# S5 and gated linear recurrence block followed by a product-key expert layer

A Trainium2 kernel in raw Bass, and a series of changes to it. Each change is traced through the code, then its result is given.

The first phase runs 1024 prompt and 8 sample tokens in three chunks of 344. SP streams weights through a four-slot ring, PE projects, and ACT and DVE form the recurrences before the sum goes to `x2_dram`. The second phase takes eight prompt tiles of 128 tokens and eight heads each: PE scores the keys, DVE picks sixteen experts, Pool gathers their `u` and `v` rows into eight-slot rings, DVE forms dot products, ACT applies the gelu, and PE accumulates into `PV`. `final` normalises `PV` into the single buffer `yo`, which SP stores; the sample tokens follow as a ninth, smaller tile. Counting semaphores order the engines and DMAs, and `dve.drain()` orders dependent vector instructions.

## The inputs

The reference program's inputs, by name, type and shape:

~~~text
x_prompt: float32 [1, 1024, 1024]
x_sample: float32 [8, 1, 1024]
state_s5_re: float32 [1, 8, 32, 64]
state_s5_im: float32 [1, 8, 32, 64]
state_lru_h: float32 [1, 8, 512]
state_conv: float32 [1, 8, 3, 512]
w_in: float32 [1, 1024, 3584]
s5_lam_re: float32 [1, 32, 64]
s5_lam_im: float32 [1, 32, 64]
s5_log_dt: float32 [1, 32]
s5_b_re: float32 [1, 32, 64, 16]
s5_b_im: float32 [1, 32, 64, 16]
s5_c_re: float32 [1, 32, 16, 64]
s5_c_im: float32 [1, 32, 16, 64]
s5_d: float32 [1, 512]
s5_w_glu: float32 [1, 512, 512]
s5_b_glu: float32 [1, 512]
conv_w: float32 [1, 4, 512]
conv_b: float32 [1, 512]
lru_w_a: float32 [1, 8, 64, 64]
lru_b_a: float32 [1, 8, 64]
lru_w_x: float32 [1, 8, 64, 64]
lru_b_x: float32 [1, 8, 64]
lru_lam: float32 [1, 8, 64]
w_proj_a: float32 [1, 512, 1024]
w_proj_b: float32 [1, 512, 1024]
w_out: float32 [1, 1024, 1024]
norm_mix: float32 [1, 1024]
norm_ffn: float32 [1, 1024]
peer_w_q: float32 [1, 1024, 2048]
peer_keys: float32 [1, 8, 2, 128, 128]
peer_u: float32 [1, 16384, 1024]
peer_v: float32 [1, 16384, 1024]
norm_final: float32 [1024]
~~~

## The kernel

This version passes the check below. Parts that the changes do not touch are left out, as marked.

~~~python
from contextlib import ExitStack
import numpy as np
import concourse.bass as bass
from concourse import mybir
F32 = mybir.dt.float32
U32 = mybir.dt.uint32
I32 = mybir.dt.int32
ALU = mybir.AluOpType
ACT = mybir.ActivationFunctionType
AX = mybir.AxisListType.X
P = 128
D = 1024
KT = D // P
SEQ = 1024
NS = 8
TOK = SEQ + NS
CH = 3
N = TOK // CH
NP_LAST = N - NS
EPS = 1e-6
DB = 512
QT = DB // P
SJ = 16
CONV = 4
HEADS = 8
TOPK = 16
NKEY = 128
RING = 4
SLOTS = 28 + 4 + 8 + 8
ROWS = [(0, 128), (128, 128), (256, N - 256)]
XROWS = 9 * P
NEG = -3.0e38
U_XL, U_U, U_YL, U_GATE, U_GA, U_GB, U_GLU, U_MIX, U_OUT, UNITS = 0, 4, 8, 12, 20, 28, 36, 40, 48, 56
EVACS = 40
def slot_unit(l):
    return l if l < 12 else l + 8
class Arena:
    def __init__(self, tensor, at=0):
        self.tensor, self.at = tensor, at
    def take(self, *dims, dt=F32):
        n = int(np.prod(dims))
        v = self.tensor[:, self.at:self.at + n]
        self.at += n
        if dt != F32:
            v = v.bitcast(dt)
        if len(dims) == 2:
            v = v.rearrange("p (a b) -> p a b", a=dims[0])
        elif len(dims) == 3:
            v = v.rearrange("p (a b c) -> p a b c", a=dims[0], b=dims[1])
        return v
def build(nc, i_, o_):
    with ExitStack() as ctx:
        ARENA = 52600
        arena = ctx.enter_context(nc.sbuf_tensor("arena", [P, ARENA], F32))
        psum = ctx.enter_context(nc.psum_tensor("psum", [P, 8, 512], F32))
        x2_dram = nc.dram_tensor("x2_scratch", (XROWS, D), F32, kind="Internal").ap()
        idx_dram = nc.dram_tensor("idx_scratch", (NS, P), U32, kind="Internal").ap()
        g_dram = nc.dram_tensor("g_scratch", (NS, P), F32, kind="Internal").ap()
        hn_dram = nc.dram_tensor("hn_scratch", (NS, D), F32, kind="Internal").ap()
        def sem(name):
            return ctx.enter_context(nc.semaphore(name))
        T = Arena(arena)
# ... lines 63 to 111 left out
        S = Arena(arena, 2 * SJ * N)
        lre, lim, ldt, th = (S.take(SJ) for _ in range(4))
        e0, e1, e2, e3, e4, e5 = (S.take(SJ) for _ in range(6))
        fre, fim = S.take(SJ), S.take(SJ)
        ei = S.take(SJ, dt=I32)
        TA, TB = 22, 16
        NT = TA + TB
# ... lines 119 to 124 left out
        W = Arena(arena, lru_at - 3 * QT * N)
# ... lines 126 to 131 left out
        HJ = SJ // 4
        big, big2 = W.take(HJ, TA * TB), W.take(HJ, TA * TB)
        assert W.at <= lru_at + 3 * QT * N
        R = Arena(arena)
# ... lines 136 to 153 left out
        cd2 = R.take(256)
        oh = R.take(2, 16, 16)
        sv = R.take(2, 16)
        ct = R.take(16)
        esh = R.take(16)
        en = R.take(16)
        esum = R.take(1)
        ersum = R.take(1)
        gn, gc = R.take(16), R.take(16)
        si = R.take(2, 16, dt=U32)
        pos = R.take(16, dt=U32)
        ab = R.take(2, 16, dt=U32)
        iab = R.take(2, 16)
        idxn = R.take(16, dt=U32)
        idxc = [R.take(16, dt=U32) for _ in range(2)]
        iota = R.take(16)
        acc = R.take(2, 4)
        ac = R.take(2, 4)
        wt = R.take(2, 4)
        ss, rt = R.take(1), R.take(1)
        ss2, rt2 = R.take(1), R.take(1)
        i8 = R.take(TOPK, HEADS, dt=U32)
        g8 = R.take(TOPK, HEADS)
        iS = R.take(HEADS, dt=U32)
        gS, accS, acS, wS = (R.take(HEADS) for _ in range(4))
        mk, mk2 = R.take(NS), R.take(NS)
        w8 = R.take(HEADS, NS)
        PEER_TOP = R.at
        IDENT_AT = lru_at + 3 * QT * N + RING * D + N
# ... lines 183 to 206 left out
        bu_ok = sem("bu_ok")
        bu_read = sem("bu_read")
        h_ok = sem("h_ok")
        y_mm = sem("y_mm")
        y_ok = sem("y_ok")
        z_ok = sem("z_ok")
        a_ok = sem("a_ok")
# ... lines 214 to 223 left out
        ms2_ok = sem("ms2_ok")
        rt2_ok = sem("rt2_ok")
        hn_ok = sem("hn_ok")
        tr_ok = sem("tr_ok")
        hnT_ok = sem("hnT_ok")
        hnc_ok = sem("hnc_ok")
        q_mm, q_ev = sem("q_mm"), sem("q_ev")
        t_mm, t_ev = sem("t_mm"), sem("t_ev")
        s_mm, s_ev = sem("s_mm"), sem("s_ev")
        cs_ok, exp_ok = sem("cs_ok"), sem("exp_ok")
        g_ok = sem("g_ok")
        idx_ok = sem("idx_ok")
        idx_taken = sem("idx_taken")
        pool_at = sem("pool_at")
        dve_at = sem("dve_at")
        u_in = [sem(f"u_in{k}") for k in range(8)]
        v_in = [sem(f"v_in{k}") for k in range(8)]
        u_free = sem("u_free")
        v_free = sem("v_free")
        gelu_ok = sem("gelu_ok")
        w_ok = sem("w_ok")
        dg_ok = sem("dg_ok")
        pv_ok = sem("pv_ok")
        fs_ok, fm_ok, fr_ok = sem("fs_ok"), sem("fm_ok"), sem("fr_ok")
        yo_ok = sem("yo_ok")
        yo_free = sem("yo_free")
        y_out = sem("y_out")
        i8_ok, sc_out, sc_in = sem("i8_ok"), sem("sc_out"), sem("sc_in")
        w8_ok = sem("w8_ok")
        B = psum[:, 2:6, :]
        PB = [psum[:, 0, :], psum[:, 1, :]]
        YB = [psum[:, 6, :], psum[:, 7, :]]
        OUTB = [[psum[:, 0, :], psum[:, 1, :]], [psum[:, 6, :], psum[:, 7, :]], [psum[:, 2, :], psum[:, 3, :]]]
        PV = psum[:, 0:2, :]
        PQ, PT, PSC = psum[:, 2, 0:256], psum[:, 3, 0:256], psum[:, 4, 0:256]
        PX = psum[:, 6:8, :]
        block = ctx.enter_context(nc.Block())
        @block.sync
        def _(sp):
            sp.dma_start(xT, i_["xT"][:, :, 0:N]).then_inc(x_in, 16)
            weights = [i_["w_in"][m] for m in range(28)] + [i_["w_glu"][m] for m in range(4)] \
                + [i_["w_ab"][m] for m in range(8)] + [i_["w_out"][m] for m in range(8)]
            def load_weights(l, c):
                width = weights[l].shape[1]
                sp.dma_start(ring[:, l % RING, 0:width], weights[l]).then_inc(slot_in[l % RING], 16)
# ... lines 269 to 278 left out
            def chunk(c, last):
# ... lines 280 to 291 left out
                if last:
                    sp.wait_ge(y_mm, SJ * CH)
                    for h in range(HEADS):
                        sp.dma_start(wq[:, :, 256 * h:256 * h + 256], i_["w_q"][:, :, 256 * h:256 * h + 256]).then_inc(wq_in[h], 16)
# ... lines 296 to 299 left out
                for tt, (r0, rn) in enumerate(ROWS):
                    sp.wait_ge(x2_ok, 6 * c + 2 * tt + 2)
                    sp.dma_start(x2_dram[bass.ds(c * N + r0, rn), :], x_tok[0:rn, tt, :]).then_inc(x2_out, 16)
            with sp.Fori(0, CH - 1) as c:
                chunk(c, False)
            chunk(CH - 1, True)
            sp.dma_start(o_["s5_s"], hS).then_inc(st_out, 16)
            sp.dma_start(o_["s5_p"], carr).then_inc(st_out, 16)
            sp.dma_start(o_["lru_p"], lcar).then_inc(st_out, 16)
            sp.dma_start(o_["lru_s"], slru).then_inc(st_out, 16)
            sp.dma_start(o_["conv_p"], xl[:, :, NP_LAST:NP_LAST + 3]).then_inc(st_out, 16)
            sp.dma_start(o_["conv_s"][:, :, 0:2, :], sconv[:, :, 1:3, :]).then_inc(st_out, 16)
            sp.dma_start(o_["conv_s"][:, :, 2, :], xl[:, :, 3 + NP_LAST:3 + N]).then_inc(st_out, 16)
            sp.wait_ge(x2_out, 16 + 48 * CH)
            sp.wait_ge(st_out, 16 * 7)
            sp.dma_start(keys, i_["keys"]).then_inc(pk_in, 16)
            sp.dma_start(nffn, i_["norm_ffn"].partition_broadcast(P)).then_inc(pk_in, 16)
            sp.dma_start(nfin, i_["norm_final"].partition_broadcast(P)).then_inc(pk_in, 16)
            sp.dma_start(x2n, x2_dram[0:P, :]).then_inc(x2n_in, 16)
            sp.sem_inc(yo_free, 1)
            with sp.Fori(0, SEQ // P) as i:
                sp.wait_ge(x2n_free, i + 1)
                sp.wait_ge(hn_ok, i + 1)
                sp.dma_start(x2n, x2_dram[bass.ds((i + 1) * P, P), :]).then_inc(x2n_in, 16)
                sp.wait_ge(yo_ok, i + 2)
                sp.dma_start(o_["y_prompt"][bass.ds(i * P, P), :], yo).then_inc(y_out, 16)
                sp.wait_ge(y_out, 16 * (i + 1))
                sp.sem_inc(yo_free, 1)
            sp.wait_ge(i8_ok, 1)
            sp.dma_start(idx_dram, i8[0:NS].rearrange("p k h -> p (k h)")).then_inc(sc_out, 16)
            sp.dma_start(g_dram, g8[0:NS].rearrange("p k h -> p (k h)")).then_inc(sc_out, 16)
            sp.dma_start(hn_dram, hnn[0:NS, :]).then_inc(sc_out, 16)
            sp.wait_ge(sc_out, 48)
            sp.dma_start(iS, idx_dram.rearrange("t (k h) -> (t k) h", h=HEADS)).then_inc(sc_in, 16)
            sp.dma_start(gS, g_dram.rearrange("t (k h) -> (t k) h", h=HEADS)).then_inc(sc_in, 16)
            for t in range(NS):
                sp.dma_start(hnc[16 * t:16 * t + 16, :], hn_dram[t].partition_broadcast(16)).then_inc(sc_in, 16)
            sp.wait_ge(yo_ok, SEQ // P + 2)
            sp.dma_start(o_["y_sample"], yo[0:NS, :]).then_inc(y_out, 16)
            sp.wait_ge(y_out, 16 * (SEQ // P + 1))
        @block.gpsimd
        def _(pool):
            pool.memset(ident, 0.0).then_inc(cz, 1)
            pool.memset(ones, 1.0).then_inc(const_ok, 1)
            pool.memset(xl[:, :, 0:CONV - 1], 0.0).then_inc(halo_ok, 1)
            pool.wait_ge(cz, 1)
            pool.affine_select(out=ident, in_=ident, compare_op=ALU.not_equal, fill=1.0, base=0,
                               pattern=[[-1, P]], channel_multiplier=1).then_inc(const_ok, 1)
            pool.iota(tau[:, 0:TA], [[TB, TA]], base=0, channel_multiplier=0,
                      allow_small_or_imprecise_dtypes=True).then_inc(const_ok, 1)
            pool.iota(tau[:, TA:NT], [[1, TB]], base=1, channel_multiplier=0,
                      allow_small_or_imprecise_dtypes=True).then_inc(const_ok, 1)
            pool.wait_ge(x2_out, 16 + 48 * CH)
            pool.wait_ge(st_out, 16 * 7)
            pool.iota(iota, [[1, 16]], base=0, channel_multiplier=0,
                      allow_small_or_imprecise_dtypes=True).then_inc(p_const, 1)
            pool.iota(mk, [[-16, NS]], base=0, channel_multiplier=1,
                      allow_small_or_imprecise_dtypes=True).then_inc(p_const, 1)
            def step(H, idxc):
                pool.wait_ge(idx_ok, H + 1)
                pool.sem_inc(pool_at, 1)
                pool.tensor_copy(idxc, idxn).then_inc(idx_taken, 1)
                pool.wait_ge(idx_taken, H + 1)
                pool.sem_inc(pool_at, 1)
                for b in range(4):
                    pool.wait_ge(u_free, 4 * H + b + 1)
                    pool.sem_inc(pool_at, 1)
                    for k in range(4 * b, 4 * b + 4):
                        pool.indirect_dma_start(uring[:, k % 8, :], None, i_["u"],
                                                bass.IndirectOffsetOnAxis(idxc[:, k:k + 1], 0)).then_inc(u_in[k % 8], 16)
                    pool.wait_ge(v_free, 4 * H + b + 1)
                    pool.sem_inc(pool_at, 1)
                    for k in range(4 * b, 4 * b + 4):
                        pool.indirect_dma_start(vring[:, k % 8, :], None, i_["v"],
                                                bass.IndirectOffsetOnAxis(idxc[:, k:k + 1], 0)).then_inc(v_in[k % 8], 16)
            with pool.Fori(0, SEQ // P * HEADS // 2) as pair:
                step(2 * pair, idxc[0])
                step(2 * pair + 1, idxc[1])
            pool.wait_ge(sc_in, 16 * (2 + NS))
            HH = SEQ // P * HEADS
            pool.wait_ge(u_free, 4 * HH + 2)
            for h in range(HEADS):
                pool.indirect_dma_start(uring[:, h, :], None, i_["u"],
                                        bass.IndirectOffsetOnAxis(iS[:, h:h + 1], 0)).then_inc(u_in[h], 16)
            pool.wait_ge(v_free, 4 * HH + 2)
            for h in range(HEADS):
                pool.indirect_dma_start(vring[:, h, :], None, i_["v"],
                                        bass.IndirectOffsetOnAxis(iS[:, h:h + 1], 0)).then_inc(v_in[h], 16)
        @block.scalar
        def _(act):
            def af(out, in_, f, **kw):
                return nc.scalar.activation(out, in_, f, **kw)
            def norm(c):
                act.wait_ge(x_in, 16 * (c + 1))
                act.wait_ge(mix_ok, KT * c)
                af(ga, xT, ACT.Square).then_inc(sq_ok, 1)
                act.wait_ge(ms_ok, c + 1)
                af(rstd, rstd, ACT.Sqrt).then_inc(rt_ok, 1)
# ... lines 398 to 404 left out
            def chunk(c, last):
# ... lines 406 to 430 left out
                for q in range(QT):
                    act.wait_ge(y_ok, QT * c + q + 1)
                    af(yS[:, q, :], yS[:, q, :], ACT.Gelu_apprx_tanh).then_inc(z_ok, 1)
                for q in range(QT):
                    act.wait_ge(unit, UNITS * c + U_GLU + q + 1)
                    af(rT[:, q, :], PB[q % 2][:, 0:N], ACT.Sigmoid, bias=bglu[:, q:q + 1]).then_inc(evac, 1)
            with act.Fori(0, CH - 1) as c:
                chunk(c, False)
                norm(c + 1)
            chunk(CH - 1, True)
            def score(H, h):
                act.wait_ge(q_mm, H + 1)
                af(qS, PQ, ACT.Copy).then_inc(q_ev, 1)
                act.wait_ge(t_mm, H + 1)
                af(qT.rearrange("p a b -> p (a b)"), PT, ACT.Copy).then_inc(t_ev, 1)
                act.wait_ge(s_mm, H + 1)
                af(sS.rearrange("p a b -> p (a b)"), PSC, ACT.Copy).then_inc(s_ev, 1)
            def soft(H):
                act.wait_ge(cs_ok, H + 1)
                af(en, esh, ACT.Exp, accum_out=esum).then_inc(exp_ok, 1)
            def prologue(i):
                act.wait_ge(x2n_in, 16 * (i + 1))
                act.wait_ge(hnc_ok, i)
                act.wait_ge(tr_ok, i)
                af(hnn, x2n, ACT.Square, accum_out=ss).then_inc(sq2_ok, 1)
                act.wait_ge(ms2_ok, i + 1)
                af(rt, ss, ACT.Sqrt).then_inc(rt2_ok, 1)
                act.wait_ge(tr_ok, i + 1)
                af(hnT.rearrange("p a b -> p (a b)"), PX.rearrange("p a b -> p (a b)"), ACT.Copy).then_inc(hnT_ok, 1)
            def step(H, soft_next=True):
                score(H + 1, None)
                for b in range(4):
                    act.wait_ge(u_free, 4 * H + b + 3)
                    af(ac[:, b % 2, :], acc[:, b % 2, :], ACT.Gelu_apprx_tanh).then_inc(gelu_ok, 1)
                    act.wait_ge(w_ok, 4 * H + b + 1)
                    act.wait_ge(v_free, 4 * H + b + 1)
                    for k in range(4):
                        ins = af(dg[:, 4 * (b % 2) + k, :], ident, ACT.Copy, scale=wt[:, b % 2, k:k + 1])
                    ins.then_inc(dg_ok, 1)
                    if b == 0:
                        soft(H + 1)
            def final(i, rows):
                if rows == P:
                    act.wait_ge(v_free, 4 * HEADS * (i + 1) + 2)
                else:
                    act.wait_ge(pv_ok, 1)
                act.wait_ge(yo_free, i + 1)
                af(yo[0:rows], PV[0:rows].rearrange("p a b -> p (a b)"), ACT.Square, accum_out=ss2[0:rows]).then_inc(fs_ok, 1)
                act.wait_ge(fm_ok, i + 1)
                af(rt2[0:rows], ss2[0:rows], ACT.Sqrt).then_inc(fr_ok, 1)
            act.wait_ge(x2_out, 16 + 48 * CH)
            act.wait_ge(st_out, 16 * 7)
            act.wait_ge(pk_in, 48)
            act.wait_ge(const_ok, 4)
            act.wait_ge(mix_ok, KT * CH)
            prologue(0)
            score(0, 0)
            soft(0)
            with act.Fori(0, SEQ // P) as i:
                act.wait_ge(u_free, 32 * i + 2)
                act.wait_ge(hn_ok, i + 1)
                af(hnc, hnn, ACT.Copy).then_inc(hnc_ok, 1)
                with act.Fori(0, HEADS - 1) as h:
                    step(i * HEADS + h)
                prologue(i + 1)
                step(i * HEADS + HEADS - 1)
                final(i, P)
            HH = SEQ // P * HEADS
# ... lines 499 to 502 left out
            af(acS, accS, ACT.Gelu_apprx_tanh).then_inc(gelu_ok, 1)
            final(SEQ // P, NS)
        @block.vector
        def _(dve):
            V = nc.vector
            def tt(out, a, b, op, *incs):
                ins = V.tensor_tensor(out, a, b, op)
                return ins
            def ts(out, a, s1, s2=None, op0=ALU.mult, op1=ALU.add):
                if s2 is None:
                    return V.tensor_scalar(out, a, s1, None, op0)
                return V.tensor_scalar(out, a, s1, s2, op0, op1)
            def chain(*steps):
                for f in steps:
                    f()
                    dve.drain()
            def norm(c):
                if isinstance(c, int):
                    dve.wait_ge(par_in, 16 * 12)
                dve.wait_ge(ss_ok, c + 1)
                ts(rstd, YB[0][:, 0:N], 1.0 / D, EPS).then_inc(ms_ok, 1)
                dve.wait_ge(rt_ok, c + 1)
                V.reciprocal(rstd, rstd)
                dve.drain()
                for k in range(KT):
                    V.scalar_tensor_tensor(out=hT[:, k], in0=xT[:, k], scalar=nmix[:, k:k + 1], in1=rstd,
                                           op0=ALU.mult, op1=ALU.mult).then_inc(hT_ok, 1)
# ... lines 530 to 537 left out
            MAGIC = 12582912.0
            chain(
                lambda: ts(e0, ldt, -87.0, 88.0, ALU.max, ALU.min),
                lambda: ts(e1, e0, 1.4426950408889634, MAGIC, ALU.mult, ALU.add),
                lambda: ts(e1, e1, MAGIC, None, ALU.subtract),
# ... lines 543 to 557 left out
            chain(
                lambda: ts(zl[2], lam, -1.0),
                lambda: tt(zl[3], lam, zl[2], ALU.min),
                lambda: V.tensor_copy(zl[0], zl[3]),
                lambda: ts(zl[5], zl[2], 0.0, None, ALU.max),
            )
            dve.sem_inc(set_a, 1)
            def bt3(a):
                return a.unsqueeze(2).to_broadcast([P, SJ, NT])
# ... lines 567 to 569 left out
            chain(
# ... lines 571 to 585 left out
                lambda: tt(q1, q1, q2, ALU.add),
                lambda: ts(q0, q0, -3.1415925, 3.1415925, ALU.max, ALU.min),
                lambda: ts(q1, q1, -3.1415925, 3.1415925, ALU.max, ALU.min),
            )
            dve.sem_inc(set_a, 1)
            dve.wait_ge(set_b, 1)
            chain(
# ... lines 593 to 629 left out
            def over(a, n):
                return a.unsqueeze(2).to_broadcast([P, SJ, n])
# ... lines 632 to 640 left out
            dve.drain()
            dve.sem_inc(bp_ok, 1)
            for part, (x, y, op) in enumerate(((0, 1, ALU.subtract), (1, 0, ALU.add))):
                w0, w1 = b0[:, :, 0:NS], b1[:, :, 0:NS]
# ... lines 645 to 659 left out
                def small(part, axis, js=js):
                    v = sc[:, part, js, 0:TA] if axis == 0 else sc[:, part, js, TA:NT]
                    return v.unsqueeze(3 if axis == 0 else 2).to_broadcast([P, HJ, TA, TB])
# ... lines 663 to 673 left out
            dve.drain()
            dve.sem_inc(bp_ok, 1)
            def two(a):
                return a.unsqueeze(1).to_broadcast([P, 2, N])
            def conv(c, q, last):
# ... lines 679 to 686 left out
                if last:
                    V.scalar_tensor_tensor(out=xc[:, q, NP_LAST:N], in0=xl[:, q, 3 + NP_LAST:3 + N],
                                           scalar=convw3[:, q:q + 1], in1=cSmp[:, q], op0=ALU.mult, op1=ALU.add)
                    dve.drain()
                dve.sem_inc(conv_ok, 1)
            def s5(c, j, last):
                even = 2 * (j % 2)
# ... lines 694 to 697 left out
                tt(rc, bu, two(cosT[:, j]), ALU.mult)
                if last:
                    tt(hS[:, :, j], pre[:, :, j], bu[:, :, NP_LAST:N], ALU.add)
                tt(rs, bu, two(sinT[:, j]), ALU.mult).then_inc(bu_read, 1)
                dve.drain()
                tt(rv[:, 0], rc[:, 0], rs[:, 1], ALU.add)
                tt(rv[:, 1], rc[:, 1], rs[:, 0], ALU.subtract)
                dve.drain()
                m = mag[:, j:j + 1].to_broadcast([P, n])
                for part in range(2):
                    V.tensor_tensor_scan(rg[:, part, 0:n], m, rv[:, part, 0:n], carr[:, part, j:j + 1], ALU.mult, ALU.add)
                dve.drain()
                tt(rc[:, :, 0:n], rg[:, :, 0:n], cosT[:, j, 0:n].unsqueeze(1).to_broadcast([P, 2, n]), ALU.mult)
                tt(rs[:, :, 0:n], rg[:, :, 0:n], sinT[:, j, 0:n].unsqueeze(1).to_broadcast([P, 2, n]), ALU.mult)
                dve.drain()
                if j >= 3:
                    dve.wait_ge(y_mm, SJ * c + j - 2)
                tt(h[:, 0, 0:n], rc[:, 0, 0:n], rs[:, 1, 0:n], ALU.subtract)
                tt(h[:, 1, 0:n], rc[:, 1, 0:n], rs[:, 0, 0:n], ALU.add)
                dve.drain()
                if last:
                    V.tensor_copy(h[:, :, n:N], hS[:, :, j])
                V.tensor_copy(carr[:, :, j:j + 1], h[:, :, n - 1:n])
                dve.drain()
                dve.sem_inc(h_ok, 1)
            def lru(c, q, last):
                n = NP_LAST if last else N
                if q == 0:
                    dve.wait_ge(tanh_ok, c + 1)
                r, s, i, a = rT[:, q], sT[:, q], iT[:, q], aT[:, q]
                ts(r, r, 1.0, None, ALU.add)
# ... lines 729 to 747 left out
                dve.drain()
                dve.sem_inc(lru_ok, 1)
            def y_tile(c, q):
                dve.wait_ge(y_mm, SJ * c + 4 * q + 4)
                V.scalar_tensor_tensor(out=yS[:, q], in0=uS[:, q], scalar=dskip[:, q:q + 1], in1=YB[q % 2][:, 0:N],
                                       op0=ALU.mult, op1=ALU.add).then_inc(y_ok, 1)
            def chunk(c, last):
                for q in range(QT):
# ... lines 756 to 779 left out
                dve.wait_ge(tok_in, 48 * (c + 1))
                for t, (r0, rn) in enumerate(ROWS):
                    for half in range(2):
                        v = x_tok[0:rn, t, 512 * half:512 * half + 512]
                        tt(v, OUTB[t][half][0:rn], v, ALU.add).then_inc(x2_ok, 1)
            with dve.Fori(0, CH - 1) as c:
                chunk(c, False)
                norm(c + 1)
            chunk(CH - 1, True)
            dve.wait_ge(x2_out, 16 + 48 * CH)
            dve.wait_ge(st_out, 16 * 7)
            dve.wait_ge(p_const, 2)
            dve.wait_ge(pk_in, 48)
            dve.sem_inc(u_free, 2)
            dve.sem_inc(yo_ok, 1)
            ts(mk2, mk, 0.0, None, ALU.is_ge)
            ts(mk, mk, 16.0, None, ALU.is_lt)
            dve.drain()
            tt(mk2, mk2, mk, ALU.mult)
            dve.drain()
            def topk(H):
                dve.wait_ge(s_ev, H + 1)
                dve.sem_inc(dve_at, 1)
                for s in range(2):
                    V.max(sv[:, s, 0:8], sS[:, s])
                dve.drain()
                for s in range(2):
                    V.max_index(si[:, s, 0:8], sv[:, s, 0:8], sS[:, s])
                    V.match_replace(sM[:, s], sv[:, s, 0:8], sS[:, s], NEG)
                dve.drain()
                for s in range(2):
                    V.max(sv[:, s, 8:16], sM[:, s])
                dve.drain()
                for s in range(2):
                    V.max_index(si[:, s, 8:16], sv[:, s, 8:16], sM[:, s])
                tt(cd, sv[:, 0].unsqueeze(2).to_broadcast([P, 16, 16]),
                   sv[:, 1].unsqueeze(1).to_broadcast([P, 16, 16]), ALU.add)
                dve.drain()
                cf = cd.rearrange("p a b -> p (a b)")
                V.max(ct[:, 0:8], cf)
                dve.drain()
                V.max_index(pos[:, 0:8], ct[:, 0:8], cf)
                V.match_replace(cd2, ct[:, 0:8], cf, NEG)
                dve.drain()
                V.max(ct[:, 8:16], cd2)
                dve.drain()
                V.max_index(pos[:, 8:16], ct[:, 8:16], cd2)
                ts(esh, ct, ct[:, 0:1], None, ALU.subtract).then_inc(cs_ok, 1)
                dve.drain()
                ts(ab[:, 0], pos, 4, None, ALU.logical_shift_right)
                ts(ab[:, 1], pos, 15, None, ALU.bitwise_and)
                dve.drain()
                for s in range(2):
                    tt(oh[:, s], ab[:, s].unsqueeze(2).to_broadcast([P, 16, 16]),
                       iota.unsqueeze(1).to_broadcast([P, 16, 16]), ALU.is_equal)
                dve.drain()
                for s in range(2):
                    tt(oh[:, s], oh[:, s], si[:, s].unsqueeze(1).to_broadcast([P, 16, 16]), ALU.mult)
                dve.drain()
                V.reduce_sum(iab, oh, AX)
                dve.drain()
                dve.wait_ge(idx_taken, H)
                V.scalar_tensor_tensor(out=idxn, in0=iab[:, 0], scalar=float(NKEY), in1=iab[:, 1],
                                       op0=ALU.mult, op1=ALU.add).then_inc(idx_ok, 1)
            def softmax(H):
                dve.wait_ge(exp_ok, H + 1)
                V.reciprocal(ersum, esum)
                dve.drain()
                ts(gn, en, ersum[:, 0:1])
                dve.drain()
            def prologue(i):
                dve.wait_ge(sq2_ok, i + 1)
                ts(ss, ss, 1.0 / D, EPS).then_inc(ms2_ok, 1)
                dve.wait_ge(rt2_ok, i + 1)
                V.reciprocal(rt, rt)
                dve.drain()
                V.scalar_tensor_tensor(out=hnn, in0=x2n, scalar=rt[:, 0:1], in1=nffn,
                                       op0=ALU.mult, op1=ALU.mult).then_inc(hn_ok, 1)
            def dots(H, b):
                for k in range(4 * b, 4 * b + 4):
                    dve.wait_ge(u_in[k % 8], 16 * (2 * H + k // 8 + 1))
                    u = uring[:, k % 8, :]
                    ins = V.tensor_tensor_reduce(out=u, in0=u, in1=hnc, scale=1.0, scalar=0.0, op0=ALU.mult,
                                                 op1=ALU.add, accum_out=acc[:, b % 2, k % 4:k % 4 + 1])
                ins.then_inc(u_free, 1)
            def weights(H, b):
                dve.wait_ge(gelu_ok, 4 * H + b + 1)
                tt(wt[:, b % 2], ac[:, b % 2], gc[:, 4 * b:4 * b + 4], ALU.mult).then_inc(w_ok, 1)
            def step(H):
                dve.drain()
                V.tensor_copy(gc, gn)
                dve.drain()
                dots(H, 0)
                weights(H, 0)
                topk(H + 1)
                dots(H, 1)
                weights(H, 1)
                softmax(H + 1)
                for b in (2, 3):
                    dots(H, b)
                    weights(H, b)
            def final(i, rows):
                dve.wait_ge(fs_ok, i + 1)
                ts(ss2[0:rows], ss2[0:rows], 1.0 / D, EPS).then_inc(fm_ok, 1)
                dve.wait_ge(fr_ok, i + 1)
                V.reciprocal(rt2[0:rows], rt2[0:rows])
                dve.drain()
                V.scalar_tensor_tensor(out=yo[0:rows], in0=PV[0:rows].rearrange("p a b -> p (a b)"),
                                       scalar=rt2[0:rows, 0:1], in1=nfin[0:rows],
                                       op0=ALU.mult, op1=ALU.mult).then_inc(yo_ok, 1)
            prologue(0)
            topk(0)
            softmax(0)
            with dve.Fori(0, SEQ // P) as i:
                dve.wait_ge(hnc_ok, i + 1)
                dve.sem_inc(dve_at, 1)
                with dve.Fori(0, HEADS - 1) as h:
                    step(i * HEADS + h)
                prologue(i + 1)
                step(i * HEADS + HEADS - 1)
                final(i, P)
            HH = SEQ // P * HEADS
            for h in range(HEADS):
                if h:
                    topk(HH + h)
                    softmax(HH + h)
                dve.wait_ge(idx_ok, HH + h + 1)
                V.tensor_copy(i8[:, :, h], idxn)
                V.tensor_copy(g8[:, :, h], gn)
                dve.drain()
                dve.sem_inc(idx_taken, 1)
            dve.sem_inc(i8_ok, 1)
            dve.wait_ge(sc_in, 16 * (2 + NS))
            for h in range(HEADS):
# ... lines 914 to 921 left out
            tt(w8, wS.unsqueeze(2).to_broadcast([P, HEADS, NS]), mk2.unsqueeze(1).to_broadcast([P, HEADS, NS]),
               ALU.mult).then_inc(w8_ok, 1)
            final(SEQ // P, NS)
        @block.tensor
        def _(pe):
            mm = nc.tensor.matmul
            def norm(c):
                pe.wait_ge(x2_ok, 6 * c)
                pe.wait_ge(sq_ok, c + 1)
                for k in range(KT):
                    ins = mm(YB[0][:, 0:N], ones, ga[:, k], start=(k == 0), stop=(k == KT - 1))
                ins.then_inc(ss_ok, 1)
# ... lines 934 to 942 left out
            pe.wait_ge(bd_in, 16)
            pe.wait_ge(par_in, 16 * 12)
            def slot(c, l):
                pe.wait_ge(slot_in[l % RING], 16 * (SLOTS // RING * c + l // RING + 1))
                return ring[:, l % RING, :]
            def project(c, n, l, rhs, k):
                w = slot(c, l)
                if n >= 2:
                    pe.wait_ge(evac, EVACS * c + n - 1)
                for t in range(k):
                    ins = mm(PB[n % 2][:, 0:N], w[:, P * t:P * t + P], rhs[:, t], start=(t == 0), stop=(t == k - 1))
                ins.then_inc(unit, 1)
            def s5_in(c, j):
                o = 32 * (j % 4)
                if j >= 2:
                    pe.wait_ge(bu_read, SJ * c + j - 1)
                pe.wait_ge(evac, EVACS * c + U_U + j // 4 + 1)
                for part in range(2):
                    ins = mm(B[:, 2 * (j % 2) + part, 0:N], bT[o:o + 32, part, j // 4], uS[o:o + 32, j // 4],
                             start=True, stop=True)
                ins.then_inc(bu_ok, 1)
            def s5_out(c, j):
                o, q = 32 * (j % 4), j // 4
                pe.wait_ge(h_ok, SJ * c + j + 1)
                if j % 4 == 0 and q >= 2:
                    pe.wait_ge(y_ok, QT * c + q - 1)
                for part in range(2):
                    ins = mm(YB[q % 2][o:o + 32, 0:N], cT[:, part, j], hb[:, j % 3, part], start=(part == 0), stop=(part == 1))
                ins.then_inc(y_mm, 1)
            def chunk(c):
                pe.wait_ge(hT_ok, KT * (c + 1))
                for n in range(U_GATE):
                    project(c, n, n, hT, KT)
                    if n == U_YL:
                        pe.wait_ge(bp_ok, 2)
                    if n > U_YL:
                        s5_in(c, n - U_YL - 1)
                for n in range(U_GATE, U_GA):
                    q, s = divmod(n - U_GATE, 2)
                    if s == 0:
# ... lines 983 to 995 left out
                for m in range(KT):
                    w = slot(c, 32 + m)
                    if m == 0:
                        pe.wait_ge(bu_read, SJ * (c + 1))
                        pe.wait_ge(a_ok, QT * (c + 1))
                    if m >= 2:
# ... lines 1002 to 1007 left out
                pe.wait_ge(evac, EVACS * (c + 1))
                pe.wait_ge(y_ok, QT * (c + 1))
                for k in range(KT):
                    w = slot(c, 40 + k)
# ... lines 1012 to 1016 left out
                    ins.then_inc(unit, 1)
            with pe.Fori(0, CH - 1) as c:
                chunk(c)
                norm(c + 1)
# ... lines 1021 to 1023 left out
            for h in range(HEADS):
                pe.wait_ge(wq_in[h], 16)
            pe.sem_inc(v_free, 2)
            def score(H, h):
                pe.wait_ge(q_ev, H)
                for k in range(KT):
                    ins = mm(PQ, hnT[:, k], wq[:, k, bass.ds(h * 256, 256)], start=(k == 0), stop=(k == KT - 1))
                ins.then_inc(q_mm, 1)
                pe.wait_ge(q_ev, H + 1)
                for s in range(2):
                    ins = nc.tensor.transpose(PT[:, P * s:P * s + P], qS[:, P * s:P * s + P], ident)
                ins.then_inc(t_mm, 1)
                pe.wait_ge(t_ev, H + 1)
                for s in range(2):
                    ins = mm(PSC[:, P * s:P * s + P], qT[:, s], keys[:, bass.ds(2 * h + s, 1), :].rearrange("p a b -> p (a b)"),
                             start=True, stop=True)
                ins.then_inc(s_mm, 1)
            def prologue(i):
                pe.wait_ge(hn_ok, i + 1)
                pe.wait_ge(hnT_ok, i)
                for k in range(KT):
                    ins = nc.tensor.transpose(PX[:, k // 4, P * (k % 4):P * (k % 4) + P], hnn[:, P * k:P * k + P], ident)
                ins.then_inc(tr_ok, 1)
                pe.wait_ge(hnT_ok, i + 1)
            def start_tile(i):
                pe.wait_ge(yo_ok, i + 1)
                pe.wait_ge(x2n_in, 16 * (i + 1))
                for half in range(2):
                    ins = mm(PV[:, half], ident, x2n[:, 512 * half:512 * half + 512], start=True, stop=False)
                ins.then_inc(x2n_free, 1)
            def step(H, hn, stop):
                score(H + 1, hn)
                for b in range(4):
                    pe.wait_ge(dg_ok, 4 * H + b + 1)
                    for k in range(4 * b, 4 * b + 4):
                        pe.wait_ge(v_in[k % 8], 16 * (2 * H + k // 8 + 1))
                        for half in range(2):
                            ins = mm(PV[:, half], dg[:, k % 8], vring[:, k % 8, 512 * half:512 * half + 512],
                                     start=False, stop=(stop and k == TOPK - 1))
                    ins.then_inc(v_free, 1)
            prologue(0)
            score(0, 0)
            with pe.Fori(0, SEQ // P) as i:
                start_tile(i)
                with pe.Fori(0, HEADS - 1) as h:
                    step(i * HEADS + h, h + 1, False)
                prologue(i + 1)
                step(i * HEADS + HEADS - 1, 0, True)
            HH = SEQ // P * HEADS
            for h in range(1, HEADS):
                pe.wait_ge(s_ev, HH + h)
                score(HH + h, h)
            pe.wait_ge(yo_ok, SEQ // P + 1)
            for half in range(2):
                mm(PV[0:NS, half], ident[:, 0:NS], x2n[:, 512 * half:512 * half + 512], start=True, stop=False)
            pe.wait_ge(w8_ok, 1)
            for h in range(HEADS):
                pe.wait_ge(v_in[h], 16 * (2 * HH + 1))
                for half in range(2):
                    ins = mm(PV[0:NS, half], w8[:, h], vring[:, h, 512 * half:512 * half + 512],
                             start=False, stop=(h == HEADS - 1))
            ins.then_inc(pv_ok, 1)
def kernel(**inputs):
    import concourse.bacc as bacc
    from concourse.bass_utils import run_bass_kernel_spmd
    a = {k: np.asarray(v) for k, v in inputs.items()}
    x = np.concatenate([a["x_prompt"][0], a["x_sample"][:, 0]], axis=0)
    def states(v):
        v = v.reshape((SJ, 2, 64) + v.shape[2:])
        return np.moveaxis(v, 0, 2).reshape((P, SJ) + v.shape[3:])
    def chans(v):
        v = v.reshape(v.shape[:-1] + (-1, P))
        return np.moveaxis(np.moveaxis(v, -1, 0), -1, 1)
    def tiles(w):
        k, m = w.shape
        return w.reshape(k // P, P, m // P, P).transpose(2, 1, 0, 3).reshape(m // P, P, k)
# ... lines 1100 to 1132 left out
    ins = {f"in_{k}": np.ascontiguousarray(v) for k, v in ins.items()}
    outs = {"y_prompt": (SEQ, D), "y_sample": (NS, D), "s5_s": (P, 2, SJ, NS), "s5_p": (P, 2, SJ),
            "lru_p": (P, QT), "lru_s": (P, QT, NS), "conv_p": (P, QT, 3), "conv_s": (P, QT, 3, NS)}
    nc = bacc.Bacc("TRN2", target_bir_lowering=False, num_devices=1)
    i_ = {k[3:]: nc.dram_tensor(k, v.shape, F32, kind="ExternalInput").ap() for k, v in ins.items()}
    o_ = {k: nc.dram_tensor(f"out_{k}", s, F32, kind="ExternalOutput").ap() for k, s in outs.items()}
# ... lines 1139 to 1141 left out
    def unstate(v):
        v = v.reshape((2, 64, SJ) + v.shape[2:])
        return np.moveaxis(v, 2, 0).reshape((32, 64) + v.shape[3:])
# ... lines 1145 to 1151 left out
~~~

## The check

Each version is built for the chip and then run in the instruction-level simulator with its race detector on. The run must end, and the outputs must be finite and agree with the reference within bounds. A version can fail by a data race (a PSUM bank conflict among them), a semaphore race, a deadlock, NaN or inf, wrong values, a read of memory that it has not written, or a refusal by the build. The simulator fills memory that was never written with NaN and refuses most reads of bytes that still belong to an earlier tile.

## Change 1, to the kernel above

~~~diff
--- before.py
+++ after.py
@@ -316,7 +316,6 @@
             sp.dma_start(nffn, i_["norm_ffn"].partition_broadcast(P)).then_inc(pk_in, 16)
             sp.dma_start(nfin, i_["norm_final"].partition_broadcast(P)).then_inc(pk_in, 16)
             sp.dma_start(x2n, x2_dram[0:P, :]).then_inc(x2n_in, 16)
-            sp.sem_inc(yo_free, 1)
             with sp.Fori(0, SEQ // P) as i:
                 sp.wait_ge(x2n_free, i + 1)
                 sp.wait_ge(hn_ok, i + 1)
@@ -474,7 +473,7 @@
                     act.wait_ge(v_free, 4 * HEADS * (i + 1) + 2)
                 else:
                     act.wait_ge(pv_ok, 1)
-                act.wait_ge(yo_free, i + 1)
+                act.wait_ge(y_out, 16 * i)
                 af(yo[0:rows], PV[0:rows].rearrange("p a b -> p (a b)"), ACT.Square, accum_out=ss2[0:rows]).then_inc(fs_ok, 1)
                 act.wait_ge(fm_ok, i + 1)
                 af(rt2[0:rows], ss2[0:rows], ACT.Sqrt).then_inc(fr_ok, 1)
@@ -710,8 +709,7 @@
                 tt(rc[:, :, 0:n], rg[:, :, 0:n], cosT[:, j, 0:n].unsqueeze(1).to_broadcast([P, 2, n]), ALU.mult)
                 tt(rs[:, :, 0:n], rg[:, :, 0:n], sinT[:, j, 0:n].unsqueeze(1).to_broadcast([P, 2, n]), ALU.mult)
                 dve.drain()
-                if j >= 3:
-                    dve.wait_ge(y_mm, SJ * c + j - 2)
+                dve.wait_ge(y_mm, SJ * c + max(j - 2, 0))
                 tt(h[:, 0, 0:n], rc[:, 0, 0:n], rs[:, 1, 0:n], ALU.subtract)
                 tt(h[:, 1, 0:n], rc[:, 1, 0:n], rs[:, 0, 0:n], ALU.add)
                 dve.drain()
~~~

The change drops the first `yo_free` increment, makes the scalar `final` wait for `y_out` at `16 * i`, and makes the `y_mm` wait in `s5` unconditional. Two things are to be checked: whether `y_out` at `16 * i` means every earlier store has finished reading `yo`, and whether `y_mm` can reach `SJ * c + max(j - 2, 0)` before `s5` writes `h`.

Each prompt store adds 16 to `y_out`, and SP passes `sp.wait_ge(y_out, 16 * (i + 1))` before its next trip, so one store is in flight at a time. `y_out` at `16 * i` thus means stores 0 to `i - 1` have ended. Store `i - 1` needs `yo_ok` at `i + 1`, which `final(i - 1)` supplies after the initial increment, so `final(i)` waits only on earlier work. For `i = 0` the threshold is 0: no store has read `yo`, and ACT itself awaited `x2_out` and `st_out`. For the sample tile it is 128, all eight stores.

From `j = 3` the `y_mm` threshold is unchanged. For `j` of 0 to 2 it is `SJ * c`, which is 0 in the first chunk. In a later chunk DVE has come through `norm(c)`, whose `ss_ok` PE raises after `chunk(c - 1)`. There PE awaited `y_ok` at `QT * c`, and the fourth `y_tile` of that chunk had itself awaited `y_mm` at `SJ * c`. The count is therefore already reached, and the added waits cannot block.

Verdict: it passes the check.

Result: the version passed the check.

## Change 2, to the kernel above

~~~diff
--- before.py
+++ after.py
@@ -316,7 +316,6 @@
             sp.dma_start(nffn, i_["norm_ffn"].partition_broadcast(P)).then_inc(pk_in, 16)
             sp.dma_start(nfin, i_["norm_final"].partition_broadcast(P)).then_inc(pk_in, 16)
             sp.dma_start(x2n, x2_dram[0:P, :]).then_inc(x2n_in, 16)
-            sp.sem_inc(yo_free, 1)
             with sp.Fori(0, SEQ // P) as i:
                 sp.wait_ge(x2n_free, i + 1)
                 sp.wait_ge(hn_ok, i + 1)
~~~

The change removes the `yo_free` increment that the sync queue makes before its loop over the prompt tiles. Two things are to be checked: whether `final(i, P)` can still see `yo_free` at `i + 1` without depending on a store that itself waits for that `final`, and whether each `Square` into `yo` still follows the end of the previous store from `yo`.

`final(0, P)` on ACT issues `act.wait_ge(yo_free, i + 1)`, a threshold of 1, before its `Square`. The remaining `sp.sem_inc(yo_free, 1)` stands at the end of SP's loop body, behind the store and `sp.wait_ge(y_out, 16 * (i + 1))`. On the first trip that store stands behind `sp.wait_ge(yo_ok, i + 2)`, a threshold of 2. `dve.sem_inc(yo_ok, 1)` gives 1; the second increment belongs to the last instruction of DVE's `final(0, P)`. That instruction follows `dve.wait_ge(fs_ok, i + 1)`, and `fs_ok` is 0 until ACT's `Square` raises it.

So ACT needs `yo_free` at 1 from SP, SP needs `yo_ok` at 2 from DVE, and DVE needs `fs_ok` at 1 from ACT. None of the three can move.

As to overwriting, each remaining increment follows a completed store, so `yo_free` at `i + 1` now means that store `i` has ended. That covers every previous store, yet it also demands the very store which `final(i, P)` must feed. The circle closes on the first tile.

Verdict: it deadlocks.

Result: the version deadlocked.

~~~text
DeadlockException: Deadlock detected!
simulate(): machine quiescent with 11 timeline(s) still parked — deadlock:
  Core 0: DVE waits for ACT, ACT waits for SP, SP waits for DVE.
  The program has branches, so an instruction said to be still to come may never run.
  Core 0: DVE is stuck at I-3143 (TensorScalarPtr, kernel.py:513): fs_ok (Sem191) is 0 and must be >= 1. ACT I-1334 (Activation, kernel.py:390) would add 1, but ACT is stuck at it; 1 more instruction would add to it.
  Core 0: ACT is stuck at I-1334 (Activation, kernel.py:390): yo_free (Sem195) is 0 and must be >= 1. SP I-477 (EventSemaphore, just before kernel.py:328) would add 1, but comes 3 instructions after I-5464, where SP is stuck.
[cut]
~~~

## Change 3, to the kernel above

~~~diff
--- before.py
+++ after.py
@@ -866,7 +866,6 @@
                 dve.wait_ge(gelu_ok, 4 * H + b + 1)
                 tt(wt[:, b % 2], ac[:, b % 2], gc[:, 4 * b:4 * b + 4], ALU.mult).then_inc(w_ok, 1)
             def step(H):
-                dve.drain()
                 V.tensor_copy(gc, gn)
                 dve.drain()
                 dots(H, 0)
~~~

The change removes the `dve.drain()` that opens the vector engine's `step`, just before `gn` is copied to `gc`. Two things are to be checked: whether the write of `gn` in `softmax` has completed on every path before `V.tensor_copy(gc, gn)` reads it, and whether the read of `gc` in the preceding `weights` has completed before that copy overwrites `gc`.

`softmax` writes `gn` with `ts(gn, en, ersum[:, 0:1])` and ends in `dve.drain()`. `softmax(0)` runs before the tile loop, and `softmax(H + 1)` runs inside `step(H)` ahead of batches 2 and 3. On every path `gn` is complete when `V.tensor_copy(gc, gn)` reads it.

The last instruction of `step(H)` is the `tt` of `weights(H, 3)`, which reads `gc[:, 12:16]`. Inside `dve.Fori(0, HEADS - 1)` seven steps run back to back, so the next datapath instruction is the copy that writes all sixteen columns of `gc`. The `gelu_ok` wait precedes that read, so among the reads of `gc` it covers those of earlier batches only. Its own increment, `w_ok`, is awaited by ACT and not by DVE, and the drain after the copy comes too late. Only a step that follows `prologue` or `final` finds a drain between.

The read of `gc` and the write over it are thus unordered, a race under the check. The Trainium skill's VectorE page measures stale values for a write followed by a read; it records none for this order, so the broken rule is the detector's.

Verdict: it fails with a data race.

Result: the version failed with a data race.

~~~text
RaceCondition: Single-core race (core 0)
WRITE(arena) without proper synchronization with prior op READ(arena) which is DVE instruction #1117, but this WRITE is only synchronized with DVE instructions through #1116.
Prior Instruction I-3015 : DVE TensorTensor wait:S[gelu_ok]>=R[DVE_tmp_3012] out=[dt.float32@arena_set+45366:[[52600, 128], [1, 4]]] in=[dt.float32@arena_set+45358:[[52600, 128], [1, 4]], dt.float32@arena_set+45166:[[52600, 128], [1, 4]]] op=AluOpType.mult  update:S[w_ok]++1
Current Instruction I-2901 : DVE TensorCopy out=[dt.float32@arena_set+45154:[[52600, 128], [1, 16]]] in=[dt.float32@arena_set+45138:[[52600, 128], [1, 16]]] 
~~~
